# A change to a kernel

A Trainium2 kernel in raw Bass. Each change is traced through the code before it is run; then its result is given, and at the end why.

## The inputs

From the reference program:

~~~python
D_MODEL = 1024
BATCH = 1
SEQ = 1024
DEPTH = 2
N_META = 16
N_A_LAYERS = DEPTH // 2
N_B_LAYERS = DEPTH - N_A_LAYERS
POOL_WINDOWS = (2, 4, 8, 16)
N_POOL_GROUPS = len(POOL_WINDOWS)
POOL_GROUP_DIM = D_MODEL // N_POOL_GROUPS
HEAD_DIM = 64
N_Q_HEADS = D_MODEL // HEAD_DIM
N_KV_HEADS = max(1, N_Q_HEADS // 8)
GROUP = N_Q_HEADS // N_KV_HEADS
ATTN_DIM = N_Q_HEADS * HEAD_DIM
KV_DIM = N_KV_HEADS * HEAD_DIM
WINDOW = 128
BLOCK = 128
N_BUCKETS = 32
MAX_DISTANCE = 128
D_FF = (((8 * D_MODEL + 2) // 3 + 255) // 256) * 256
EPS = 1e-6
PAD_FRONT = (-N_META) % BLOCK
DEPTH_2 = 1
D_MIX = D_MODEL
D_A = D_MIX // 2
D_B = D_MIX - D_A
HEAD_A = 64
G_A = D_A // HEAD_A
HEAD_B = 64
H_B = D_B // HEAD_B
CHUNK = 128
DECAY_RANK = 64
ICLR_RANK = 64
LN_EPS = 1e-5
GN_EPS = 64e-5
ALPHA = (2 * DEPTH_2) ** 0.25
BETA = (8 * DEPTH_2) ** -0.25
N_COLS_A = 3 * D_A
N_COLS_B = 4 * D_B + DECAY_RANK + ICLR_RANK
N_COLS = N_COLS_A + N_COLS_B
_drawn_inputs = setup_inputs
def setup_inputs(seed=0):
    out = dict(first_inputs(seed))
    for name, value in second_inputs(seed + 1).items():
        if name != "x":
            out[name + "_2"] = value
    return out
def setup_inputs(seed=0):
    import zlib
    import numpy as np
    out = dict(_drawn_inputs(seed))
    spreads = {}
    factors = {'b_k': 24.984,
     'b_q': 3.522,
     'sinks': 8.0,
     'ln_v_g_2': 6.254,
     'ln_v_b_2': 28.554,
     'w_up_2': 4.854,
     'k_k_2': 25.876,
     'gn_g_2': 8.0,
     'gn_b_2': 42.921,
     'ln_b_2': 2.858,
     'b_spatial_2': 3.606}
    for name, (base, spread) in spreads.items():
        noise = np.random.default_rng([zlib.crc32(name.encode()), seed]).standard_normal(out[name].shape)
        drawn = base * np.exp(spread * noise) if base else spread * noise
        out[name] = __import__('jax').numpy.asarray(drawn.astype(out[name].dtype))
    for name, factor in factors.items():
        out[name] = (out[name] * factor).astype(out[name].dtype)
    return out
~~~

## The kernel

This version passes the check below. Parts that the changes do not touch are left out, as marked.

~~~python
import concourse.bass as bass
from concourse import mybir
from contextlib import ExitStack, contextmanager
f32 = mybir.dt.float32
f32r = mybir.dt.float32r
ALU = mybir.AluOpType
ACT = mybir.ActivationFunctionType
P = 128
D = 1024
KC = D // P
SEQ = 1024
META = 16
NT = SEQ // P
TOK = META + SEQ
FF = 2816
NQ = FF // P
# ... lines 17 to 21 left out
PAD = P - META
NEG = -1e30
TILES_META = [(0, META)] + [(META + P * i, P) for i in range(NT)]
TILES_SEQ = [(P * i, P) for i in range(NT)]
SLICES_META = [(0, 348), (348, 346), (694, 346)]
SLICES_SEQ = [(0, 512), (512, 512)]
# ... lines 28 to 45 left out
DA = 512
GA = DA // HD
COLS_A = 3 * DA
NB = 17
# ... lines 50 to 111 left out
class Builder:
    def __init__(self, nc, ctx, ins, out):
        self.nc, self.ctx, self.ins, self.out = nc, ctx, ins, out
# ... lines 115 to 117 left out
        self.Y = self.sb(ctx, "Y", [P, NT + 1, D])
        self.res = [nc.dram_tensor(f"residual{i}", [TOK, D], f32, kind="Internal").ap() for i in range(4)]
    def sb(self, ctx, name, shape, dt=f32, side="left"):
        return ctx.enter_context(self.nc.sbuf_tensor(name, shape, dt, side=side))
    def ps(self, ctx, name, shape, dt=f32):
        return ctx.enter_context(self.nc.psum_tensor(name, shape, dt))
# ... lines 124 to 139 left out
    def alloc_x(self, ctx, name, tokens, side="left"):
        self.XH = self.sb(ctx, name + "XH", [P, KC, tokens], f32r, side)
        self.XL = self.sb(ctx, name + "XL", [P, KC, tokens], f32r, side)
# ... lines 143 to 149 left out
def pool_stage(b):
    nc, ins = b.nc, b.ins
    G = len(POOLS)
    with b.stage() as ctx:
        cst = b.sb(ctx, "pool_constants", [P, C_HOT])
        xin = b.sb(ctx, "xin", [P, 3, D])
        junk = b.sb(ctx, "sq_junk", [P, D])
        xn = b.sb(ctx, "xn", [P, 3, D])
        gpre = b.sb(ctx, "gpre", [P, D])
        scale = b.sb(ctx, "pool_scale_rows", [P, D])
        wraw = b.sb(ctx, "wraw", [P, 2 * G, 256])
        wH = b.sb(ctx, "wH", [P, 2 * G, 256], f32r)
        wL = b.sb(ctx, "wL", [P, 2 * G, 256], f32r)
# ... lines 163 to 172 left out
        N = len(TILES_META)
        with nc.Block() as block:
            @block.sync
            def _(sp):
                for t, (_, r) in enumerate(TILES_META):
                    if t >= 3:
                        sp.wait_ge(s_xn, t - 2)
                    src = ins["meta_tokens"] if t == 0 else ins["x"][0, P * (t - 1):P * t, :]
# ... lines 181 to 191 left out
            def _(act):
                act.wait_ge(s_eps, 1)
                def square(t):
                    r = TILES_META[t][1]
                    act.wait_ge(loaded[t % 3], 16 * (t // 3 + 1))
                    act.activation(junk[0:r], xin[0:r, t % 3], ACT.Square, accum_out=ss[0:r, t:t + 1]).then_inc(s_ss, 1)
                    act.wait_ge(s_ss, t + 1)
                    act.activation(sd[0:r, t:t + 1], ss[0:r, t:t + 1], ACT.Sqrt, bias=b.eps[0:r], scale=1.0 / D).then_inc(s_sd, 1)
                for t in range(N + 1):
# ... lines 201 to 204 left out
                    if t == 0:
                        act.wait_ge(s_w, 16)
                        act.activation(wH[:, :, :], wraw[:, :, :], ACT.Copy).then_inc(s_wh, 1)
# ... lines 208 to 214 left out
            def _(dve):
                dve.wait_ge(s_cst, 48)
                def norm(t):
# ... lines 218 to 223 left out
                    dve.scalar_tensor_tensor(xn[0:r, t % 3], xin[0:r, t % 3], rs[0:r, t:t + 1], gpre[0:r], ALU.mult, ALU.mult).then_inc(s_xn, 1)
                for t in range(N + 3):
# ... lines 226 to 228 left out
                    if t == 0:
                        dve.wait_ge(s_wh, 1)
                        dve.tensor_tensor(wL[:, :, :], wraw[:, :, :], wH[:, :, :].bitcast(f32), ALU.subtract).then_inc(s_wl, 1)
# ... lines 232 to 238 left out
                    if 2 <= t < N + 2:
                        k, r = t - 2, TILES_META[t - 2][1]
                        dve.wait_ge(s_mx, k + 1)
                        dve.tensor_tensor(b.Y[0:r, k], mx[0:r, k % 2], scale[0:r], ALU.mult).then_inc(s_y, 1)
            @block.tensor
            def _(pe):
                pe.wait_ge(s_cst, 48)
                for t in range(N + 1):
# ... lines 247 to 261 left out
                    if t >= 1:
# ... lines 263 to 267 left out
                        for g in range(G):
                            for i in range(2):
                                c = 2 * g + i
                                o = mx[0:r, k % 2, 256 * g:256 * (g + 1)]
                                pe.matmul(o, pH[:, k % 2, c, 0:r], wH[:, c], start=(i == 0), stop=False)
                                pe.matmul(o, pL[:, k % 2, c, 0:r], wH[:, c], start=False, stop=False)
                                last = pe.matmul(o, pH[:, k % 2, c, 0:r], wL[:, c], start=False, stop=(i == 1))
                        last.then_inc(s_mx, 1)
class Tail:
    STEPS = 5
    def __init__(self, b, ctx, name, tiles, residual, store, post_gain, pre_gain=None, modulate=None, cols=None,
                 ready=None, junk=None, loads=2, slots=2):
        self.b, self.tiles, self.residual, self.store = b, tiles, residual, store
        self.post_gain, self.pre_gain, self.modulate = post_gain, pre_gain, modulate
        self.loads, self.slots, self.N = loads, slots, len(tiles)
        self.cols = cols or (lambda t: slice(tiles[t][0], tiles[t][0] + tiles[t][1]))
        self.ready = ready or (lambda eng, t: None)
        self.rx = b.sb(ctx, name + "rx", [P, loads, D])
        self.junk = junk if junk is not None else b.sb(ctx, name + "junk", [P, D])
        self.xn = b.sb(ctx, name + "xn", [P, 2, D])
        self.gpost = b.sb(ctx, name + "gpost", [P, D])
        self.gpre = b.sb(ctx, name + "gpre", [P, D]) if pre_gain is not None else None
        self.scale = b.sb(ctx, name + "scale", [P, D]) if modulate else None
        self.shift = b.sb(ctx, name + "shift", [P, D]) if modulate else None
        self.st = b.sb(ctx, name + "st", [P, 6, 9])
        self.tp = b.ps(ctx, name + "tp", [P, slots, KC, P])
        names = [f"rx{i}" for i in range(loads)] + ["gains", "ss1", "sd1", "r1", "xg", "x", "ss2", "sd2", "r2", "xn", "tp", "xh", "xl", "stored"]
        self.s = {n: b.sem(ctx, name + n) for n in names}
    def load_gains(self, sp):
        s = self.s["gains"]
        sp.dma_start(self.gpost[:, :], rows_of(self.post_gain)).then_inc(s, 16)
        self.gains = 16
        if self.gpre is not None:
            sp.dma_start(self.gpre[:, :], rows_of(self.pre_gain)).then_inc(s, 16)
            self.gains += 16
        if self.modulate:
            sp.dma_start(self.scale[:, :], rows_of(self.modulate[0])).then_inc(s, 16)
            sp.dma_start(self.shift[:, :], rows_of(self.modulate[1])).then_inc(s, 16)
            self.gains += 32
    def load(self, sp, t):
        r = self.tiles[t][1]
        if t >= self.loads:
            sp.wait_ge(self.s["x"], t - self.loads + 1)
        sp.dma_start(self.rx[0:r, t % self.loads], self.residual(t)).then_inc(self.s[f"rx{t % self.loads}"], 16)
    def keep(self, sp, t):
        c, r = self.tiles[t]
        sp.wait_ge(self.s["x"], t + 1)
        sp.dma_start(self.store[c:c + r, :], self.b.Y[0:r, t]).then_inc(self.s["stored"], 16)
    def sync(self, sp):
        ahead = self.loads - 1
        for t in range(ahead):
            self.load(sp, t)
        for t in range(self.N):
            if t + ahead < self.N:
                self.load(sp, t + ahead)
# ... lines 323 to 334 stand in the diff
        act.wait_ge(self.s[total], t + 1)
        act.activation(st[0:r, row + 1, t:t + 1], st[0:r, row, t:t + 1], ACT.Sqrt, bias=self.b.eps[0:r], scale=1.0 / D).then_inc(self.s[root], 1)
    def scalar(self, act, k):
        s = self.s
        if k < self.N:
            self.ready(act, k)
            self._square(act, k, 0, "ss1", "sd1")
        if 0 <= k - 2 < self.N and not self.modulate:
            act.wait_ge(s["x"], k - 1)
            self._square(act, k - 2, 3, "ss2", "sd2")
        if 0 <= k - 3 < self.N:
            t = k - 3
            act.wait_ge(s["tp"], t + 1)
            act.activation(self.b.XH[:, :, self.cols(t)], self.tp[:, t % self.slots, :, 0:self.tiles[t][1]], ACT.Copy).then_inc(s["xh"], 1)
    def vector(self, dve, k):
        s, st, Y, xn = self.s, self.st, self.b.Y, self.xn
        if k == 0:
            dve.wait_ge(s["gains"], self.gains)
        if k < self.N:
            t, r = k, self.tiles[k][1]
            self.ready(dve, t)
            dve.wait_ge(s["sd1"], t + 1)
            dve.reciprocal(st[0:r, 2, t:t + 1], st[0:r, 1, t:t + 1]).then_inc(s["r1"], 1)
            dve.wait_ge(s["r1"], t + 1)
            dve.scalar_tensor_tensor(Y[0:r, t], Y[0:r, t], st[0:r, 2, t:t + 1], self.gpost[0:r], ALU.mult, ALU.mult).then_inc(s["xg"], 1)
        lag = self.slots + 2
        if 0 <= k - lag < self.N:
            t = k - lag
            r, o = self.tiles[t][1], self.cols(t)
            dve.wait_ge(s["xh"], t + 1)
            dve.tensor_tensor(self.b.XL[:, :, o], self.tp[:, t % self.slots, :, 0:r], self.b.XH[:, :, o].bitcast(f32), ALU.subtract).then_inc(s["xl"], 1)
        if 0 <= k - 2 < self.N:
            t = k - 2
            r = self.tiles[t][1]
            if self.modulate:
                dve.wait_ge(s["x"], t + 1)
# ... lines 371 to 388 stand in the diff
        if t >= self.slots:
            pe.wait_ge(self.s["xl"], t - self.slots + 1)
        for f in range(KC):
            last = pe.transpose(self.tp[:, t % self.slots, f, 0:r], self.xn[0:r, t % 2, f * P:(f + 1) * P], self.b.ident[0:r, 0:r])
        last.then_inc(self.s["tp"], 1)
def post_stage(b, name, tiles, residual, store, post_gain, pre_gain=None, **more):
    with b.stage() as ctx:
        tail = Tail(b, ctx, name, tiles, residual, store, post_gain, pre_gain, loads=3, **more)
        with b.nc.Block() as block:
# ... lines 398 to 405 left out
            def _(act):
                for k in range(tail.N + tail.STEPS):
                    tail.scalar(act, k)
            @block.vector
            def _(dve):
                for k in range(tail.N + tail.STEPS):
                    tail.vector(dve, k)
            @block.tensor
# ... lines 414 to 440 stand in the diff
            return wgu[:, bass.ds(NQ + q, 1)].rearrange("p c k f -> p (c k) f")
        def down_src(q):
            return wdn[bass.ds(q * P, P), :]
        with nc.Block() as block:
            @block.sync
            def _(sp):
# ... lines 447 to 453 left out
                def down(q):
                    sp.wait_ge(s["dlo"], q)
                    sp.dma_start(raw[:, 2].rearrange("p k f -> p (k f)"), down_src(q)).then_inc(s["rd"], 16)
                gate_up(0, first=True)
                gate_up(1)
                with sp.Fori(0, NQ - 2) as q:
                    gate_up(q + 2)
# ... lines 461 to 469 stand in the diff
                    if wait_slot:
                        act.wait_ge(s["unit"], (q - 1) * NS)
                    act.wait_ge(s["rg"], 16 * q + 16)
                    act.activation(wH[:, slot, 0], raw[:, 0], ACT.Copy).then_inc(s["ghi"], 1)
                    act.wait_ge(s["ru"], 16 * q + 16)
                    act.activation(wH[:, slot, 1], raw[:, 1], ACT.Copy).then_inc(s["uhi"], 1)
                def split_down(q, c):
                    act.wait_ge(s["down"], (q - c) * NTL)
                    act.wait_ge(s["rd"], 16 * q + 16)
                    act.activation(dH[:, c], raw[:, 2].rearrange("p k f -> p (k f)"), ACT.Copy).then_inc(s["dhi"], 1)
                def unit(q, n, slot, c, first=False):
# ... lines 481 to 483 left out
                    act.wait_ge(s["unit"], u + 1)
                    if not first:
                        act.wait_ge(s["mul"], u - 1)
                    act.activation(sg[:, i, 0:w], gu[:, i, 0, 0:w], ACT.Silu).then_inc(s["silu"], 1)
                    act.wait_ge(s["mul"], u + 1)
                    act.activation(hH[:, slot, c, c0:c0 + w], hf[:, i, 0:w], ACT.Copy).then_inc(s["hh"], 1)
                def step(g, slot, first=False, final=False):
                    for c in range(2):
                        q = 2 * g + c
                        if not (final and c == 1):
                            split_gate_up(q + 1, (c + 1) % 2, wait_slot=not (first and c == 0))
# ... lines 495 to 499 left out
                step(0, 0, first=True)
                with act.Fori(0, (NG - 3) // 2) as j:
                    step(2 * j + 1, 1)
                    step(2 * j + 2, 0)
                step(NG - 2, 1)
# ... lines 505 to 510 stand in the diff
                    dve.wait_ge(s["ghi"], q + 1)
                    dve.tensor_tensor(wL[:, slot, 0], raw[:, 0], wH[:, slot, 0].bitcast(f32), ALU.subtract).then_inc(s["glo"], 1)
                    dve.wait_ge(s["uhi"], q + 1)
                    dve.tensor_tensor(wL[:, slot, 1], raw[:, 1], wH[:, slot, 1].bitcast(f32), ALU.subtract).then_inc(s["ulo"], 1)
# ... lines 515 to 517 left out
                def unit(q, n, slot, c):
                    c0, w = slices[n]
                    u = q * NS + n
                    i = (c * NS + n) % 2
                    dve.wait_ge(s["silu"], u + 1)
# ... lines 523 to 529 stand in the diff
                        y = b.Y[0:r, t, 512 * half:512 * (half + 1)]
# ... lines 531 to 536 stand in the diff
                        if not (final and c == 1):
                            split_gate_up(q + 1, (c + 1) % 2)
                        if not first:
                            split_down(q - 2, c)
                        for n in range(NS):
# ... lines 542 to 546 left out
                dve.sem_inc(s["acc"], ND)
                step(0, 0, first=True)
                with dve.Fori(0, (NG - 3) // 2) as j:
                    step(2 * j + 1, 1)
                    step(2 * j + 2, 0)
                step(NG - 2, 1)
# ... lines 553 to 559 stand in the diff
                    for c in range(2):
                        q = 2 * g + c
                        pe.wait_ge(s["ulo"], q + 1)
                        for n, (c0, w) in enumerate(slices):
                            i = (c * NS + n) % 2
# ... lines 565 to 567 left out
                            for j in range(2):
                                o = gu[:, i, j, 0:w]
                                for k in range(KC):
                                    xh, xl = b.XH[:, k, c0:c0 + w], b.XL[:, k, c0:c0 + w]
                                    pe.matmul(o, wH[:, c, j, k], xh, start=(k == 0), stop=False)
# ... lines 573 to 579 stand in the diff
                        t, half = i // 2, i % 2
                        t0, r = tiles[t]
                        o = dn[0:r, (slot * ND + i) % 4]
                        pe.wait_ge(s["acc"], (g + 1) * ND + i - 3)
                        for c in range(2):
                            hh, hl = hH[:, slot, c, t0:t0 + r], hL[:, slot, c, t0:t0 + r]
                            wh, wl = (w[:, c, 512 * half:512 * (half + 1)] for w in (dH, dL))
                            pe.matmul(o, hh, wh, start=(c == 0), stop=False)
# ... lines 588 to 593 stand in the diff
                    down(2 * j, 0)
                    gate_up(2 * j + 2, 0)
                    down(2 * j + 1, 1)
                gate_up(NG - 2, 1)
# ... lines 598 to 604 stand in the diff
    def gpsimd(self, pool):
        pass
    def scalar(self, act):
        pass
    def vector(self, dve, m):
        pass
    def tensor(self, pe, m):
        pass
def project_features(b, name, chunks, small, evac_act, evac_dve=None, raws=3, guests=()):
# ... lines 614 to 619 left out
    with b.stage() as ctx:
        raw = b.sb(ctx, name + "raw", [P, raws, KC, P])
        wH = b.sb(ctx, name + "wH", [P, 2, KC, P], f32r)
        wL = b.sb(ctx, name + "wL", [P, 2, KC, P], f32r)
        pr = b.ps(ctx, name + "pr", [P, 4, 512])
        s = {n: b.sem(ctx, name + n) for n in ("r0", "r1", "r2", "small", "gained", "hi", "lo", "unit", "act", "dve")}
        with b.nc.Block() as block:
            @block.sync
            def _(sp):
                for dst, src in small:
                    sp.dma_start(dst, src).then_inc(s["small"], 16)
# ... lines 631 to 643 left out
            def _(act):
# ... lines 645 to 647 left out
                def split(m):
# ... lines 649 to 651 left out
                    if m >= 2:
                        act.wait_ge(s["unit"], of[m - 2][-1] + 1)
                    act.activation(wH[:, m % 2], raw[:, m % raws], ACT.Copy).then_inc(s["hi"], 1)
                split(0)
                for m in range(M):
                    if m + 1 < M:
                        split(m + 1)
                    for u in of[m]:
                        _, n, c0, w = units[u]
                        act.wait_ge(s["unit"], u + 1)
# ... lines 662 to 667 left out
            def _(dve):
# ... lines 669 to 674 left out
                def split(m):
                    dve.wait_ge(s["hi"], m + 1)
                    dve.tensor_tensor(wL[:, m % 2], raw[:, m % raws], wH[:, m % 2].bitcast(f32), ALU.subtract).then_inc(s["lo"], 1)
# ... lines 678 to 714 left out
def project_tokens(b, name, weights, parts, small, evac, on_act=False, slots=2, raws=3, make_tail=None, order=None, side=None):
    order = order or list(range(parts))
    LAG = 3
    with b.stage() as ctx:
        raw = b.sb(ctx, name + "raw", [P, raws, 2, 512])
        wH = b.sb(ctx, name + "wH", [P, slots, KC, 512], f32r)
        wL = b.sb(ctx, name + "wL", [P, slots, KC, 512], f32r)
        pr = b.ps(ctx, name + "pr", [P, 4, 512])
        s = {n: b.sem(ctx, name + n) for n in ("r0", "r1", "r2", "small", "hi", "lo", "unit", "out")}
        src = weights.rearrange("(k p) f -> p k f", p=P)
        tail = make_tail(ctx, lambda eng, t: eng.wait_ge(s["out"], (parts - 1) * NT + t + 1)) if make_tail else None
# ... lines 726 to 831 left out
    def sync(self, sp, m):
        ins, table = self.b.ins, self.table
        if m == 0:
            sp.dma_start(self.rel[0:32, :], ins["rel_bias"]).then_inc(self.s_in, 16)
            sp.dma_start(self.hot[:, :], ins["cst"][0:33, C_HOT:C_HOT + self.W]).then_inc(self.s_in, 16)
            sp.dma_start(self.sinks[:, :], rows_of(ins["sinks"][0])).then_inc(self.s_in, 16)
        if m == 3:
            sp.wait_ge(self.s_ge, 1)
            sp.dma_start(table, self.g[:, :].rearrange("h (o w) -> h o w", o=1).broadcast_to([HEADS, P, self.W])).then_inc(self.s_out, 16)
        if m == 7:
            sp.wait_ge(self.s_out, 16)
            skew = bass.AP(tensor=table.tensor, offset=P - 1, ap=[[self.W - 1, P], [P * self.W, HEADS], [1, 2 * P]])
            sp.dma_start(self.bias_rows[:, :, :], skew).then_inc(self.s_read, 16)
        if m > 7 and m == self.end:
            sp.wait_ge(self.s_read, 16)
    def gpsimd(self, pool):
        pool.memset(self.rel[32:33, :], NEG).then_inc(self.s_neg, 1)
        pool.wait_ge(self.s_neg, 1)
    def tensor(self, pe, m):
        if m == 1:
            pe.wait_ge(self.s_in, 48)
            pe.wait_ge(self.s_neg, 1)
            pe.matmul(self.pb[:, 0:self.W], self.rel[:, :], self.hot[:, :], start=True, stop=True).then_inc(self.s_g, 1)
    def vector(self, dve, m):
        if m == 1:
            dve.wait_ge(self.s_g, 1)
            dve.tensor_copy(self.g[:, :], self.pb[:, 0:self.W]).then_inc(self.s_ge, 1)
class AdaGuest(Guest):
    def __init__(self, b, ctx, rows, end):
        self.b, self.rows, self.end = b, rows, end
        Y = b.Y[:, :, :].rearrange("p t d -> p (t d)")
        self.acc = Y[:, 0:3 * D]
# ... lines 864 to 870 left out
        ins, s = self.b.ins, self.s
# ... lines 872 to 885 left out
    def gpsimd(self, pool):
        pool.memset(self.acc, 0.0).then_inc(self.s["zero"], 1)
        pool.memset(self.ones[:, :], 1.0).then_inc(self.s["zero"], 1)
    def scalar(self, act):
        act.wait_ge(self.s["c"], 16)
        act.activation(self.cs[:, :], self.cc[:, :], ACT.Silu).then_inc(self.s["cs"], 1)
    def vector(self, dve, m):
        s = self.s
        if 1 <= m <= KC:
            k = m - 1
            if k == 0:
                dve.wait_ge(s["cs"], 1)
                dve.wait_ge(s["bias"], 16)
            dve.wait_ge(s[f"w{k % 2}"], 16 * (k // 2 + 1))
            if k:
                dve.wait_ge(s["sum"], k)
            dve.scalar_tensor_tensor(self.acc, self.w[k % 2], self.cs[:, k:k + 1], self.acc, ALU.mult, ALU.add).then_inc(s["sum"], 1)
        if m == self.end:
            for c in range(6):
                dve.wait_ge(s["mm"], c + 1)
                dve.tensor_scalar(self.w[0][0:1, 512 * c:512 * (c + 1)], self.pm[:, c % 2], 1.0 if c // 2 == 1 else 0.0, None, ALU.add).then_inc(s["row"], 1)
    def tensor(self, pe, m):
        s = self.s
        if m == self.end:
            pe.wait_ge(s["zero"], 2)
            pe.wait_ge(s["sum"], KC)
            for c in range(6):
                if c >= 2:
                    pe.wait_ge(s["row"], c - 1)
                pe.matmul(self.pm[:, c % 2], self.ones[:, :], self.acc[:, 512 * c:512 * (c + 1)], start=True, stop=True).then_inc(s["mm"], 1)
# ... lines 916 to 922 left out
    def sync(self, sp, m):
        if m == 4:
            sp.wait_ge(self.kv, self.keys)
            sp.wait_ge(self.s["zero"], 3)
            sp.dma_start(self.KT[HD:P, 0, :], self.KT[0:HD, 0, :]).then_inc(self.s["dup"], 16)
            sp.dma_start(self.KT[0:HD, 1, :], self.KT[HD:P, 1, :]).then_inc(self.s["dup"], 16)
        if m == 8:
            sp.wait_ge(self.s["dup"], 32)
    def gpsimd(self, pool):
        zero = self.s["zero"]
        pool.memset(self.KT[0:HD, 0, 0:PAD], 0.0).then_inc(zero, 1)
        pool.wait_ge(zero, 1)
        pool.memset(self.KT[HD:P, 1, 0:PAD], 0.0).then_inc(zero, 1)
        pool.wait_ge(zero, 2)
        pool.memset(self.VT[:, 0:PAD], 0.0).then_inc(zero, 1)
        pool.wait_ge(zero, 3)
    def tensor(self, pe, m):
        if m == 4:
            pe.wait_ge(self.kv, self.keys + 3)
            pe.wait_ge(self.s["zero"], 3)
        if 4 <= m < 7:
            if m > 4:
                pe.wait_ge(self.s["moved"], m - 4)
            for i in range(3):
                t = 3 * (m - 4) + i
                last = pe.transpose(self.tv[:, i], self.VT[:, P * t:P * (t + 1)], self.b.ident[:, :])
            last.then_inc(self.s["turned"], 1)
    def vector(self, dve, m):
        if 4 <= m < 7:
            dve.wait_ge(self.s["turned"], m - 3)
            dve.tensor_copy(self.V[:, 3 * (m - 4):3 * (m - 3), :], self.tv[:, 0:3]).then_inc(self.s["moved"], 1)
def attention_stage(b, KT, V, QT, bias_rows, sinks):
# ... lines 955 to 957 left out
    with b.stage() as ctx:
# ... lines 959 to 963 left out
        tp = b.ps(ctx, "attn_tp", [P, 2, 4, P])
        op = b.ps(ctx, "op", [P, 2, 512])
        s = {n: b.sem(ctx, "attn_" + n) for n in ("qk", "max", "nm", "dm", "exp", "es", "den", "rd", "pn", "tp", "pT", "pv", "xh", "xl", "mask")}
        U = NT * NP
        LAST = U + 4
        WARM = 4
        def unit(u):
            return order[u // NP], u % NP, (u % NP) // (NP // KVH)
        with nc.Block() as block:
            @block.tensor
            def _(pe):
                for k in range(LAST):
# ... lines 976 to 986 left out
                    if 2 <= k < U + 2:
# ... lines 988 to 994 left out
                        last.then_inc(s["tp"], 1)
# ... lines 996 to 1007 left out
            def _(dve):
                for k in range(LAST):
                    if k < U:
# ... lines 1011 to 1019 left out
                        for e in range(2):
                            h = 2 * p + e
                            dve.tensor_tensor_reduce(out=lg[:, k % 3, e], in0=qk[:, k % 2, e, 0:2 * P], in1=bias_rows[:, h], scale=1.0, scalar=sinks[:, h:h + 1],
                                                     op0=ALU.add, op1=ALU.max, accum_out=m[:, i, e:e + 1]).then_inc(s["max"], 1)
# ... lines 1024 to 1026 left out
                    if 1 <= k < U + 1:
# ... lines 1028 to 1030 left out
                        dve.tensor_tensor(den[:, i], es[:, i], rsum[:, i], ALU.add).then_inc(s["den"], 1)
# ... lines 1032 to 1043 left out
            def _(act):
                for k in range(1, LAST):
                    if k < U + 1:
# ... lines 1047 to 1049 left out
                        if u >= 4:
                            act.wait_ge(s["tp"], u - 3)
# ... lines 1052 to 1056 left out
                    if 2 <= k < U + 2:
                        u = k - 2
                        act.wait_ge(s["tp"], u + 1)
                        if u >= 2:
                            act.wait_ge(s["pv"], u - 1)
                        act.activation(pT[:, u % 2], tp[:, u % 2], ACT.Copy).then_inc(s["pT"], 1)
                    if 3 <= k < U + 3:
                        u = k - 3
# ... lines 1065 to 1079 stand in the diff
        with b.stage() as c2:
            VT = b.sb(c2, "VT", [P, P * (NT + 1)])
            bq = b.sb(c2, "bq", [P, KC])
            bq8 = b.sb(c2, "bq8", [P, KC])
# ... lines 1084 to 1096 left out
            def evac(act, m, n, c0, w, bank, _, u):
                cols = slice(P + c0, P + c0 + w) if c0 < SEQ else slice(PAD, P)
                if m == 0:
                    act.activation(KT[0:HD, 0, cols], bank[0:HD], ACT.Identity, bias=bk[0:HD]).then_inc(kvg.kv, 1)
                    act.activation(KT[HD:P, 1, cols], bank[HD:P], ACT.Identity, bias=bk[HD:P]).then_inc(kvg.kv, 1)
                    act.wait_ge(kvg.kv, 2 * n + 2)
                    return None
                if m == 1:
                    act.activation(VT[:, cols], bank, ACT.Identity, bias=bv[:, :]).then_inc(kvg.kv, 1)
# ... lines 1106 to 1122 left out
class SpatialGate:
# ... lines 1124 to 1131 left out
        self.st = b.sb(ctx, "ln_st", [P, 5, NT * GA])
        self.vm = b.ps(ctx, "vm", [P, 4, 512])
        self.s = {n: b.sem(ctx, "gmlp_" + n) for n in ("in", "mask", "eps", "sq", "sd", "vn", "mm", "o", "ug", "chain")}
    def sync(self, sp):
        ins, s_in = self.b.ins, self.s["in"]
        sp.dma_start(self.gv[:, :], rows_of(ins["ln_v_g_2"].rearrange("g d -> (g d)"))).then_inc(s_in, 16)
        sp.dma_start(self.bv[:, :], rows_of(ins["ln_v_b_2"].rearrange("g d -> (g d)"))).then_inc(s_in, 16)
        sp.dma_start(self.ws[:, :, :], ins["w_spatial_2"]).then_inc(s_in, 16)
        sp.dma_start(self.bs[:, :], ins["b_spatial_2"]).then_inc(s_in, 16)
    def gpsimd(self, pool):
        s = self.s
        pool.memset(self.eps[:, :], 1e-5).then_inc(s["eps"], 1)
        pool.wait_ge(s["chain"], 3)
        pool.tensor_tensor(self.sq[:, :, :], self.V, self.V, ALU.mult).then_inc(s["sq"], 1)
        pool.wait_ge(s["in"], 64)
        pool.affine_select(out=self.ws[:, :, :], in_=self.ws[:, :, :], compare_op=ALU.is_ge, fill=0.0, base=0,
                           pattern=[[0, GA], [1, P]], channel_multiplier=-1).then_inc(s["mask"], 1)
    def scalar(self, act, c):
        if c == 1:
            act.wait_ge(self.s["eps"], 1)
            act.wait_ge(self.s["chain"], 4)
            act.activation(self.st[:, 3], self.st[:, 2], ACT.Sqrt, bias=self.eps[:, :], scale=1.0 / HD).then_inc(self.s["sd"], 1)
    def vector(self, dve, c, out):
        s, st, U, V = self.s, self.st, self.U, self.V
        grp = lambda x: x.rearrange("p t (g d) -> p (t g) d", d=HD)
        row = lambda x, i: x[:, i].rearrange("p (g o) -> p g o", o=1).broadcast_to([P, NT * GA, HD])
        tiles = lambda x: x[:, :].rearrange("p (o f) -> p o f", o=1).broadcast_to([P, NT, DA])
# ... lines 1159 to 1182 left out
    def tensor(self, pe):
        s = self.s
        pe.wait_ge(s["mask"], 1)
        pe.wait_ge(s["vn"], 1)
        for g in range(GA):
            if g >= 4:
                pe.wait_ge(s["o"], g - 3)
            pe.matmul(self.vm[:, g % 4], self.ws[:, g], self.V[:, :, HD * g:HD * (g + 1)], start=True, stop=True).then_inc(s["mm"], 1)
def gmlp_stage(b):
    U = b.Y[:, 0:4].rearrange("p a (t f) -> p (a t) f", f=DA)
    V = b.Y[:, 4:8].rearrange("p a (t f) -> p (a t) f", f=DA)
    with b.stage() as ctx:
        G = b.sb(ctx, "G", [P, NT, DA])
        def evac(act, c, t, bank):
            dst, f = ((V, ACT.Gelu_apprx_tanh), (U, ACT.Gelu_apprx_tanh), (G, ACT.Silu))[c]
            return act.activation(dst[:, t], bank, f)
        project_tokens(b, "w_in_a_", b.ins["w_in_2"], 3, [], evac, on_act=True, slots=1, order=[1, 0, 2], side=SpatialGate(b, ctx, U, V, G))
class KeepGuest(Guest):
    def __init__(self, b, ctx, out_a):
        self.b, self.out_a, self.kept = b, out_a, b.sem(ctx, "out_a_kept")
    def sync(self, sp, m):
        if m == 2:
            sp.dma_start(self.out_a, self.b.Y[:, 0:4].rearrange("p a (t f) -> p (a t) f", f=DA)).then_inc(self.kept, 16)
        if m == NB:
            sp.wait_ge(self.kept, 16)
def recurrent_inputs(b, PB, out_a):
    ins = b.ins
# ... lines 1210 to 1234 left out
def recurrent_gates(b, PB, kk, ab, bv, lw):
    nc, ins = b.nc, b.ins
    r, k, v, gate = (PB[:, 4 * i:4 * i + 4] for i in range(4))
    with b.stage() as ctx:
# ... lines 1239 to 1241 left out
        cols = b.sb(ctx, "gate_cols", [P, 5, 4])
# ... lines 1243 to 1253 left out
        first = {n: units.index((n, 0)) for n in ("norm", "decay", "back", "rate", "bonus")}
# ... lines 1255 to 1358 left out
def recurrence_stage(b, PB, kk, ab, lw):
    nc, ins = b.nc, b.ins
    LV = 6
    r, k, v = (PB[:, 4 * i:4 * i + 4] for i in range(3))
    with b.stage() as ctx:
# ... lines 1364 to 1408 left out
        def rows(i):
            return slice(HD * i, HD * (i + 1))
# ... lines 1411 to 1418 left out
        def slot(t, l):
            return (t * (LV - 1) + l) % 2
        with nc.Block() as block:
# ... lines 1422 to 1548 left out
            def _(pe):
# ... lines 1550 to 1556 left out
                def chain(t, seg):
# ... lines 1558 to 1582 left out
                    if seg in (1, 2):
# ... lines 1584 to 1591 left out
                        left, name = (ab, "rb") if seg == 1 else (k, "rk")
# ... lines 1593 to 1690 left out
def recurrent_output(b, PB, bv):
    nc, ins = b.nc, b.ins
    y, gate = PB[:, 0:4], PB[:, 12:16]
    with b.stage() as ctx:
# ... lines 1695 to 1698 left out
        cols = b.sb(ctx, "gn_cols", [P, 2, 4])
# ... lines 1700 to 1780 left out
def join_stage(b, PB, out_a):
    nc = b.nc
    gate = PB[:, 12:16]
    with b.stage() as ctx:
        a = b.sb(ctx, "out_a_in", [P, 2, DA])
        tp = b.ps(ctx, "join_tp", [P, 2, 4, P])
        s_a = [b.sem(ctx, f"join_a{i}") for i in range(2)]
        s_tp, s_h, s_l, s_gh, s_gl = (b.sem(ctx, "join_" + n) for n in ("tp", "h", "l", "gh", "gl"))
        with nc.Block() as block:
# ... lines 1790 to 1805 left out
            def _(act):
                for t in range(NT):
# ... lines 1808 to 1811 left out
                    act.activation(b.XH[:, 0:4, P * t:P * (t + 1)], tp[:, t % 2], ACT.Copy).then_inc(s_h, 1)
            @block.vector
            def _(dve):
                for t in range(NT):
                    if t % 2 == 0:
                        c = t // 2
                        dve.wait_ge(s_gh, c + 1)
                        dve.tensor_tensor(b.XL[:, 4 + c], gate[:, c], b.XH[:, 4 + c].bitcast(f32), ALU.subtract).then_inc(s_gl, 1)
                    dve.wait_ge(s_h, t + 1)
                    o = (slice(None), slice(0, 4), slice(P * t, P * (t + 1)))
                    dve.tensor_tensor(b.XL[o], tp[:, t % 2], b.XH[o].bitcast(f32), ALU.subtract).then_inc(s_l, 1)
class FinalTail:
    STEPS = 3
    ALPHA = 2 ** 0.25
    def __init__(self, b, ctx, x, out, ready):
        self.b, self.x, self.out, self.ready = b, x, out, ready
        self.rx = b.sb(ctx, "fin_x", [P, 2, D])
# ... lines 1829 to 1832 left out
        self.st = b.sb(ctx, "fin_st", [P, NT, 2, 6])
        self.mv = b.sb(ctx, "fin_mv", [P, NT, 2])
        self.sd = b.sb(ctx, "fin_sd", [P, 3, NT])
        self.s = {n: b.sem(ctx, "fin_" + n) for n in ("x0", "x1", "gb", "eps", "z", "st", "mv", "sd", "rs", "shift", "c", "n", "o", "out")}
    def load_gains(self, sp):
        sp.dma_start(self.g[:, :], rows_of(self.b.ins["ln_g_2"])).then_inc(self.s["gb"], 16)
        sp.dma_start(self.be[:, :], rows_of(self.b.ins["ln_b_2"])).then_inc(self.s["gb"], 16)
    def sync(self, sp):
        s = self.s
        for t in range(NT + 3):
            if t < NT:
                if t >= 2:
                    sp.wait_ge(s["z"], t - 1)
                sp.dma_start(self.rx[:, t % 2], self.x[P * t:P * (t + 1), :]).then_inc(s[f"x{t % 2}"], 16)
            if t >= 3:
                u = t - 3
                sp.wait_ge(s["o"], u + 1)
                sp.dma_start(self.out[0, P * u:P * (u + 1), :], self.b.Y[:, u]).then_inc(s["out"], 16)
        sp.wait_ge(s["out"], 16 * NT)
    def gpsimd(self, pool):
        s, Y = self.s, self.b.Y
        pool.memset(self.eps[:, :], 1e-5).then_inc(s["eps"], 1)
        pool.wait_ge(s["gb"], 32)
        for t in range(NT):
            pool.wait_ge(s["n"], t + 1)
            pool.tensor_tensor(Y[:, t], Y[:, t], self.be[:, :], ALU.add).then_inc(s["o"], 1)
    def scalar(self, act, k):
        s = self.s
        if k == 0:
            act.wait_ge(s["eps"], 1)
        if k < NT:
            act.wait_ge(s["mv"], k + 1)
            act.activation(self.sd[:, 0, k:k + 1], self.mv[:, k, 1:2], ACT.Sqrt, bias=self.eps[:, :]).then_inc(s["sd"], 1)
        if 1 <= k < NT + 1:
            t = k - 1
            act.wait_ge(s["shift"], t + 1)
            act.activation(self.z[:, t % 3], self.z[:, t % 3], ACT.Identity, bias=self.sd[:, 2, t:t + 1], scale=self.sd[:, 1, t:t + 1]).then_inc(s["c"], 1)
    def vector(self, dve, k):
        s, z, sd = self.s, self.z, self.sd
        if k < NT:
# ... lines 1873 to 1876 left out
            dve.scalar_tensor_tensor(z[:, k % 3], self.rx[:, k % 2], self.ALPHA, self.b.Y[:, k], ALU.mult, ALU.add).then_inc(s["z"], 1)
            dve.wait_ge(s["z"], k + 1)
            for h in range(2):
                dve.bn_stats(self.st[:, k, h], z[:, k % 3, 512 * h:512 * (h + 1)]).then_inc(s["st"], 1)
            dve.wait_ge(s["st"], 2 * k + 2)
            dve.bn_aggr(self.mv[:, k], self.st[:, k].rearrange("p a b -> p (a b)")).then_inc(s["mv"], 1)
        if 2 <= k < NT + 2:
# ... lines 1884 to 1887 left out
            dve.tensor_tensor(self.b.Y[:, t], z[:, t % 3], self.g[:, :], ALU.mult).then_inc(s["n"], 1)
        if k < NT:
            dve.wait_ge(s["sd"], k + 1)
            dve.reciprocal(sd[:, 1, k:k + 1], sd[:, 0, k:k + 1]).then_inc(s["rs"], 1)
            dve.wait_ge(s["rs"], k + 1)
# ... lines 1893 to 1909 stand in the diff
        bv = b.Y[:, 0:4]
        lw = b.Y[:, 4:8].rearrange("p a (t f) -> p (a t) f", f=DA)
        recurrent_gates(b, PB, kk, ab, bv, lw)
        recurrence_stage(b, PB, kk, ab, lw)
        recurrent_output(b, PB, bv)
    with ExitStack() as right:
# ... lines 1916 to 1919 left out
        project_tokens(b, "w_out_", ins["w_out_2"], 2, [(gate_rows, rows_of(gate))],
                       lambda dve, c, t, bank: dve.tensor_tensor(b.Y[:, t, 512 * c:512 * (c + 1)], bank, gate_rows[:, 512 * c:512 * (c + 1)], ALU.mult),
                       make_tail=lambda ctx, ready: FinalTail(b, ctx, x4, b.out, ready))
def program(nc, ins, out):
    with ExitStack() as ctx:
        b = Builder(nc, ctx, ins, out)
        meta, x = ins["meta_tokens"], ins["x"]
        with ExitStack() as first:
# ... lines 1928 to 1938 stand in the diff
    nc = bacc.Bacc("TRN2", target_bir_lowering=False, num_devices=1)
    arrays = {f"in_{n}": a for n, a in lay_out(inputs).items()}
    ins = {n[3:]: nc.dram_tensor(n, a.shape, mybir.dt.from_np(a.dtype), kind="ExternalInput").ap() for n, a in arrays.items()}
    out = nc.dram_tensor("out", (1, SEQ, D), f32, kind="ExternalOutput").ap()
# ... lines 1943 to 1945 left out
~~~

## The check

Each version is built for the chip and then run in the instruction-level simulator with its race detector on. The run must end, and the outputs must be finite and agree with the reference within bounds. A version can fail by a data race, a semaphore race, a deadlock, NaN or inf, wrong values, a read of memory that it has not written, or a refusal by the build. The simulator fills memory that was never written with NaN and refuses most reads of bytes that still belong to an earlier tile. The race detector takes semaphore waits and drains, with what follows from them, as order. Queue order serves between TensorE's matmuls and transposes, except in the row-tile case below; on another engine it does not order a compute instruction's write after an earlier compute instruction's read, whatever the distance. It also counts as data races, when nothing orders them, two engines on one PSUM bank and 32-partition quadrant, reads included; two matmuls from different row tiles of one tiling mode into one bank and quadrant; and two Pool instructions in which different Q7 cores both read or both write the same 16 partitions, the cores being counted from each operand's start partition. A wait on an engine's compute instruction covers its earlier compute instructions. Most reads of SBUF or PSUM bytes last written under another tensor's name are refused, padding included.

## Change 1, to the kernel above

~~~diff
--- before.py
+++ after.py
@@ -323,12 +323,23 @@
             self.keep(sp, t)
         sp.wait_ge(self.s["stored"], 16 * self.N)
     def gpsimd(self, pool):
-        s, Y = self.s, self.b.Y
-        for t in range(self.N):
-            r = self.tiles[t][1]
-            pool.wait_ge(s[f"rx{t % self.loads}"], 16 * (t // self.loads + 1))
-            pool.wait_ge(s["xg"], t + 1)
-            pool.tensor_tensor(Y[0:r, t], Y[0:r, t], self.rx[0:r, t % self.loads], ALU.add).then_inc(s["x"], 1)
+        s, Y, xn = self.s, self.b.Y, self.xn
+        for k in range(self.N + 2):
+            if k < self.N:
+                t, r = k, self.tiles[k][1]
+                pool.wait_ge(s[f"rx{t % self.loads}"], 16 * (t // self.loads + 1))
+                pool.wait_ge(s["xg"], t + 1)
+                pool.tensor_tensor(Y[0:r, t], Y[0:r, t], self.rx[0:r, t % self.loads], ALU.add).then_inc(s["x"], 1)
+            if k >= 2 and self.gpre is None:
+                t = k - 2
+                r = self.tiles[t][1]
+                pool.wait_ge(s["r2"], t + 1)
+                if self.modulate:
+                    pool.tensor_tensor(xn[0:r, t % 2], xn[0:r, t % 2], self.shift[0:r], ALU.add).then_inc(s["xn"], 1)
+                else:
+                    if t >= 2:
+                        pool.wait_ge(s["tp"], t - 1)
+                    pool.tensor_scalar(xn[0:r, t % 2], Y[0:r, t], self.st[0:r, 5, t:t + 1], None, ALU.mult).then_inc(s["xn"], 1)
     def _square(self, act, t, row, total, root):
         r, st = self.tiles[t][1], self.st
         act.activation(self.junk[0:r], self.b.Y[0:r, t], ACT.Square, accum_out=st[0:r, row, t:t + 1]).then_inc(self.s[total], 1)
@@ -371,18 +382,14 @@
                 if t >= 2:
                     dve.wait_ge(s["tp"], t - 1)
                 dve.tensor_tensor(xn[0:r, t % 2], Y[0:r, t], self.scale[0:r], ALU.mult).then_inc(s["r2"], 1)
-                dve.wait_ge(s["r2"], t + 1)
-                dve.tensor_tensor(xn[0:r, t % 2], xn[0:r, t % 2], self.shift[0:r], ALU.add).then_inc(s["xn"], 1)
             else:
                 dve.wait_ge(s["sd2"], t + 1)
                 dve.reciprocal(st[0:r, 5, t:t + 1], st[0:r, 4, t:t + 1]).then_inc(s["r2"], 1)
-                dve.wait_ge(s["r2"], t + 1)
-                if t >= 2:
-                    dve.wait_ge(s["tp"], t - 1)
                 if self.gpre is not None:
+                    dve.wait_ge(s["r2"], t + 1)
+                    if t >= 2:
+                        dve.wait_ge(s["tp"], t - 1)
                     dve.scalar_tensor_tensor(xn[0:r, t % 2], Y[0:r, t], st[0:r, 5, t:t + 1], self.gpre[0:r], ALU.mult, ALU.mult).then_inc(s["xn"], 1)
-                else:
-                    dve.tensor_scalar(xn[0:r, t % 2], Y[0:r, t], st[0:r, 5, t:t + 1], None, ALU.mult).then_inc(s["xn"], 1)
     def tensor(self, pe, t):
         r = self.tiles[t][1]
         pe.wait_ge(self.s["xn"], t + 1)
@@ -414,27 +421,30 @@
             def _(pe):
                 for t in range(tail.N):
                     tail.tensor(pe, t)
-def ffn_stage(b, name, layer, tiles, slices):
+def ffn_stage(b, name, layer, tiles, slices, make_tail):
     nc, ins = b.nc, b.ins
     NS, NTL = len(slices), len(tiles)
     ND = 2 * NTL
     NG = NQ // 2
+    LAG = 7
     WMAX = max(w for _, w in slices)
     wgu = ins["w_gate_up"][layer].rearrange("c p k f -> p c k f")
     wdn = ins["w_down"][layer]
     with b.stage() as ctx:
         raw = b.sb(ctx, name + "raw", [P, 3, KC, P])
-        wH = b.sb(ctx, name + "wH", [P, 2, 2, KC, P], f32r)
-        wL = b.sb(ctx, name + "wL", [P, 2, 2, KC, P], f32r)
         dH = b.sb(ctx, name + "dH", [P, 2, D], f32r)
         dL = b.sb(ctx, name + "dL", [P, 2, D], f32r)
         hH = b.sb(ctx, name + "hH", [P, 2, 2, TOK], f32r)
         hL = b.sb(ctx, name + "hL", [P, 2, 2, TOK], f32r)
         sg = b.sb(ctx, name + "sg", [P, 2, WMAX])
         hf = b.sb(ctx, name + "hf", [P, 2, WMAX])
-        gu = b.ps(ctx, name + "gu", [P, 2, 2, 512])
         dn = b.ps(ctx, name + "dn", [P, 4, 512])
+        with ExitStack() as early:
+            wH = b.sb(early, name + "wH", [P, 2, 2, KC, P], f32r)
+            wL = b.sb(early, name + "wL", [P, 2, 2, KC, P], f32r)
+            gu = b.ps(early, name + "gu", [P, 2, 2, 512])
         s = {n: b.sem(ctx, name + n) for n in ("rg", "ru", "rd", "ghi", "uhi", "dhi", "glo", "ulo", "dlo", "unit", "silu", "mul", "hh", "hl", "down", "acc", "zero")}
+        tail = make_tail(ctx, lambda eng, t: eng.wait_ge(s["acc"], NG * ND + 2 * t + 2))
         def gate_src(q):
             return wgu[:, bass.ds(q, 1)].rearrange("p c k f -> p (c k) f")
         def up_src(q):
@@ -461,9 +471,13 @@
                     down(q)
                 down(NQ - 2)
                 down(NQ - 1)
+                sp.wait_ge(s["unit"], NQ * NS)
+                tail.load_gains(sp)
+                tail.sync(sp)
             @block.gpsimd
             def _(pool):
                 pool.memset(b.Y[:, 0:NTL, :], 0.0).then_inc(s["zero"], 1)
+                tail.gpsimd(pool)
             @block.scalar
             def _(act):
                 def split_gate_up(q, slot, wait_slot=True):
@@ -505,6 +519,8 @@
                 step(NG - 1, 0, final=True)
                 split_down(NQ - 2, 0)
                 split_down(NQ - 1, 1)
+                for k in range(NTL + tail.STEPS):
+                    tail.scalar(act, k)
             @block.vector
             def _(dve):
                 def split_gate_up(q, slot):
@@ -523,7 +539,7 @@
                     dve.tensor_tensor(hf[:, i, 0:w], sg[:, i, 0:w], gu[:, i, 1, 0:w], ALU.mult).then_inc(s["mul"], 1)
                     dve.wait_ge(s["hh"], u + 1)
                     dve.tensor_tensor(hL[:, slot, c, c0:c0 + w], hf[:, i, 0:w], hH[:, slot, c, c0:c0 + w].bitcast(f32), ALU.subtract).then_inc(s["hl"], 1)
-                def adds(g, par):
+                def adds(g, par, final=False):
                     for i in range(ND):
                         t, half = i // 2, i % 2
                         r = tiles[t][1]
@@ -531,6 +547,8 @@
                         dve.wait_ge(s["down"], g * ND + i + 1)
                         dve.wait_ge(s["acc"], g * ND + i + 1)
                         dve.tensor_tensor(y, dn[0:r, (par * ND + i) % 4], y, ALU.add).then_inc(s["acc"], 1)
+                        if final and half == 1:
+                            tail.vector(dve, t)
                 def step(g, slot, first=False, final=False):
                     for c in range(2):
                         q = 2 * g + c
@@ -553,7 +571,9 @@
                 step(NG - 1, 0, final=True)
                 split_down(NQ - 2, 0)
                 split_down(NQ - 1, 1)
-                adds(NG - 1, 0)
+                adds(NG - 1, 0, final=True)
+                for k in range(NTL, NTL + tail.STEPS):
+                    tail.vector(dve, k)
             @block.tensor
             def _(pe):
                 def gate_up(g, slot, first=False):
@@ -573,7 +593,7 @@
                                     pe.matmul(o, wH[:, c, j, k], xl, start=False, stop=False)
                                     last = pe.matmul(o, wL[:, c, j, k], xh, start=False, stop=(k == KC - 1))
                             last.then_inc(s["unit"], 1)
-                def down(g, slot):
+                def down(g, slot, final=False):
                     pe.wait_ge(s["dlo"], 2 * g + 2)
                     pe.wait_ge(s["hl"], (2 * g + 2) * NS)
                     for i in range(ND):
@@ -588,6 +608,8 @@
                             pe.matmul(o, hh, wl, start=False, stop=False)
                             last = pe.matmul(o, hl, wh, start=False, stop=(c == 1))
                         last.then_inc(s["down"], 1)
+                        if final and half == 1 and t >= LAG:
+                            tail.tensor(pe, t - LAG)
                 gate_up(0, 0, first=True)
                 with pe.Fori(0, (NG - 3) // 2) as j:
                     gate_up(2 * j + 1, 1)
@@ -598,7 +620,9 @@
                 down(NG - 3, 0)
                 gate_up(NG - 1, 0)
                 down(NG - 2, 1)
-                down(NG - 1, 0)
+                down(NG - 1, 0, final=True)
+                for t in range(NTL - LAG, NTL):
+                    tail.tensor(pe, t)
 class Guest:
     def sync(self, sp, m):
         pass
@@ -1065,15 +1089,11 @@
                         n, p, _ = unit(u)
                         act.wait_ge(s["pv"], u + 1)
                         act.activation(b.XH[:, p, P * n:P * (n + 1)], op[:, u % 2, 0:P], ACT.Copy).then_inc(s["xh"], 1)
-def layer1_mixer(b, residual_in, residual_out, x1, ada_rows):
+def layer1_mixer(b, residual_out, x1, ada_rows):
     ins = b.ins
     with b.stage() as ctx:
         KT = b.sb(ctx, "KT", [P, KVH, P * (NT + 1)])
         V = b.sb(ctx, "V", [P, NT + 1, P])
-        def rows(src):
-            return lambda t: src[TILES_META[t][0]:TILES_META[t][0] + TILES_META[t][1], :]
-        post_stage(b, "p1", TILES_META, rows(residual_in), residual_out, ins["norm_ffn_post"][0],
-                   cols=lambda t: slice(P * (t - 1), P * t) if t else slice(SEQ, TOK))
         QT = b.sb(ctx, "QT", [P, KC, SEQ])
         bias_rows = b.sb(ctx, "bias_rows", [P, HEADS, 2 * P])
         sinks = b.sb(ctx, "sinks_rows", [P, HEADS])
@@ -1893,17 +1913,15 @@
             dve.scalar_tensor_tensor(sd[:, 2, k:k + 1], self.mv[:, k, 0:1], -1.0, sd[:, 1, k:k + 1], ALU.mult, ALU.mult).then_inc(s["shift"], 1)
     def tensor(self, pe, t):
         pass
-def second_block(b, x3, x4, ada_rows):
+def second_block(b, x4, ada_rows, right):
     nc, ins = b.nc, b.ins
-    shift, scale1, gate = (ada_rows[0, D * i:D * (i + 1)] for i in range(3))
+    gate = ada_rows[0, 2 * D:3 * D]
     out_a = nc.dram_tensor("out_a", [P, NT, DA], f32, kind="Internal").ap()
-    with ExitStack() as right:
-        b.alloc_x(right, "b2", SEQ, "right")
-        post_stage(b, "p3", TILES_SEQ, lambda t: x3[P * t:P * (t + 1), :], x4, ins["norm_ffn_post"][1], modulate=(scale1, shift))
-        gmlp_stage(b)
-        left = ExitStack()
-        PB = b.sb(left, "PB", [P, NB, SEQ])
-        recurrent_inputs(b, PB, out_a)
+    gmlp_stage(b)
+    left = ExitStack()
+    PB = b.sb(left, "PB", [P, NB, SEQ])
+    recurrent_inputs(b, PB, out_a)
+    right.close()
     with ExitStack() as ctx:
         kk = b.sb(ctx, "kk", [P, 4, SEQ])
         ab = b.sb(ctx, "ab", [P, 4, SEQ])
@@ -1928,11 +1946,16 @@
             b.alloc_x(first, "b1", TOK, "right")
             pool_stage(b)
             post_stage(b, "p0", TILES_META, lambda t: meta if t == 0 else x[0, P * (t - 1):P * t, :], b.res[0], ins["norm_mix_post"][0], ins["norm_ffn_pre"][0])
-            ffn_stage(b, "f0", 0, TILES_META, SLICES_META)
+            ffn_stage(b, "f0", 0, TILES_META, SLICES_META, lambda ctx, ready: Tail(
+                b, ctx, "p1", TILES_META, lambda t: b.res[0][TILES_META[t][0]:TILES_META[t][0] + TILES_META[t][1], :], b.res[1], ins["norm_ffn_post"][0],
+                cols=lambda t: slice(P * (t - 1), P * t) if t else slice(SEQ, TOK), ready=ready))
             ada_rows = nc.dram_tensor("ada_rows", [1, 3 * D], f32, kind="Internal").ap()
-            layer1_mixer(b, b.res[0], b.res[1], b.res[2], ada_rows)
-            ffn_stage(b, "f1", 1, TILES_SEQ, SLICES_SEQ)
-        second_block(b, b.res[2], b.res[3], ada_rows)
+            layer1_mixer(b, b.res[1], b.res[2], ada_rows)
+            x3, x4 = b.res[2], b.res[3]
+            shift, scale1 = (ada_rows[0, D * i:D * (i + 1)] for i in range(2))
+            ffn_stage(b, "f1", 1, TILES_SEQ, SLICES_SEQ, lambda ctx, ready: Tail(
+                b, ctx, "p3", TILES_SEQ, lambda t: x3[P * t:P * (t + 1), :], x4, ins["norm_ffn_post"][1], modulate=(scale1, shift), ready=ready))
+            second_block(b, x4, ada_rows, first)
 def kernel(**inputs):
     import concourse.bacc as bacc
     from concourse.bass_utils import run_bass_kernel_spmd
~~~

### Trace

1. The diff, in order.
- `Tail.gpsimd`: the Pool engine still adds the residual (`x`). Two trips later, when `gpre is None`, it also makes `xn[t % 2]` and increments `xn`.
- `Tail.vector`: the shift add, the gainless `tensor_scalar` and their waits leave VectorE. VectorE keeps the `scale` multiply, the reciprocal and the `gpre` form.
- `ffn_stage`: `make_tail` and `LAG = 7` are added. `wH`, `wL` and `gu` sit in an `early` stack closed before the tail allocates, and `dn` now precedes `gu`.
- sync: waits `unit >= NQ * NS`, then `load_gains` and `tail.sync`. gpsimd runs `tail.gpsimd` after the memset. scalar runs `tail.scalar` after `split_down(NQ - 1, 1)`.
- vector: the final `adds` calls `tail.vector(dve, t)` after each tile's second half, with the remaining steps afterwards.
- tensor: the final `down` calls `tail.tensor(pe, t - LAG)` for `t >= LAG`, with the last LAG tiles afterwards.
- `layer1_mixer` and `second_block` lose p1 and p3. `second_block` uses b1's XH/XL and closes `right`. `program` is rewired.

2. Space and aliasing. `wH` and `wL` are each 2·2·8·128·4 = 16384 B, 32768 together.
 - The f0 tail is rx 8192, junk 4096, xn 8192, gpost 4096 and st 216, or 24792 B, which fits in the freed bytes.
 - The f1 tail adds scale and shift (8192) for 32984 B, 216 beyond them.
 - The f1 sum is Y 36864, X 66560, raw 12288, dH/dL 16384, hH/hL 33280, sg/hf 8192 and tail 32984: 206552 B, plus the small constants on lines left out. Against about 212800 B, about 6200 B remain for those.
 - PSUM: `tp` is 2·8·128·4 = 8192 B, four banks, exactly `gu`'s; `dn` holds the other four.

3. Can a tail write land on `wH` or `wL` while they are read? `sp.wait_ge(s["unit"], NQ * NS)` puts the loads after the last gate/up matmul, and that matmul follows VectorE's splits through `ulo`. ACT writes `junk` only after `ready`, which needs final adds that follow the last `down` work. For `tp` over `gu`, the first transpose waits for `xn`, which depends on `acc` and so on VectorE work issued after its last read of `gu`. ACT's Silu reads precede `mul`. These orders hold.

4. Pool form. For t=0 at k=2, the Pool waits `r2 >= 1`. In the modulated form this follows VectorE's multiply, and VectorE had waited for `gains`, so `shift` is present. In the plain form, `st[.,5,t]` is covered by `r2`, and the `tp >= t-1` wait protects `xn[t % 2]`. Y[t] was written by the Pool itself, and `r2` follows `x >= t+1`. All operands start at partition 0 in SBUF, so each core keeps its own partitions and no PSUM is touched.

5. The `ready` count. `acc` starts with `sem_inc(s["acc"], ND)`. After the final round's add i it stands at ND + (NG-1)·ND + i + 1 = NG·ND + i + 1. For i = 2t+1 that is NG·ND + 2t + 2, equal to the wait.

6. Do the engines make progress in the final round? Let B = NG·ND.
 - PE, item i: `pe.wait_ge(s["acc"], (g + 1) * ND + i - 3)` is `acc >= B + i - 3`.
 - PE, first transpose: `t >= LAG` means t=7, after item i=15.
 - VectorE: adds i=2t and 2t+1, then `tail.vector(t)`.
 - ACT: `scalar(0)`, `scalar(1)` and so on. `scalar(k)` squares tile k, then tile k-2 if not modulated, then from k=3 waits `tp >= k-2`.

7. First trips.
 - t=0: adds 0 and 1 give acc = B+2. ACT `scalar(0)` gives sd1=1. VectorE `vector(0)` passes once gains arrive and gives xg=1. The Pool gives x=1.
 - t=1: acc = B+4, sd1=2.
 - t=2: acc = B+6, sd1=3. VectorE handles tile 0 for r2: modulated after `x >= 1`; plain after `sd2 >= 1` from ACT `scalar(2)`. The Pool makes xn=1.
 - t=3: acc = B+8. ACT `scalar(3)` squares tile 3 first (sd1=4), tile 1 in the plain form, and then reaches `act.wait_ge(s["tp"], t + 1)` with t=0, so it needs tp >= 1. VectorE `vector(3)` needs sd1 >= 4 and for tile 1 x >= 2 or sd2 >= 2, all of which arrive.

8. Middle trip, t=4. VectorE adds i=8 and 9, giving acc = B+10, and calls `vector(4)`. Its first wait is `sd1 >= 5`, which comes from ACT `scalar(4)`. ACT is still inside `scalar(3)`, waiting for tp >= 1. Even without that wait, `lag = self.slots + 2` = 4 makes `vector(4)` wait `xh >= 1`, which needs the same transpose.

9. Can PE reach `tail.tensor(0)`? Item 12 needs acc >= B+9 and item 13 needs B+10; both are met. Item 14, tile 7's first half, needs acc >= B+11. VectorE has supplied B+10 and its next add, i=10, stands behind `vector(4)`. The first transpose is behind item 15, which needs B+12. The `dn` slots permit only four outstanding items, and nothing else increments `acc`.

10. Is some tick miscounted? `acc` was confirmed by `ready` in step 5 and by the adds' own wait: `g * ND + i + 1` is the value after the previous round's add i. The PE wait means that add i-4 is done, matching `% 4` of `dn`. ND is 18 in f0 and 16 in f1, so item 14 exists in both. The cycle is PE item 14 → VectorE add 10 → `vector(4)` → ACT `scalar(4)` → ACT `scalar(3)`'s tp wait → PE transpose 0 → PE item 15 → item 14. In-order issue on each engine makes it independent of timing.

11. Remaining places. f0 uses `b.res[0]`, which p0 stored and waited for through `stored`. With loads=2, `sync` loads t=2 after x >= 1, sound. b1's XH is 1024 B larger across both halves than b2's; recurrent_inputs holds Y 36864 + X 66560 + PB 69632 + project 24576 (raws=2) = 197632 B, with its own tensors, on lines left out, not counted. `right.close()` empties the stack, so the outer exit has nothing left to close. Consumers of the wider XH in `recurrent_inputs` are left out.

12. Weighing. The aliasing and the Pool handoffs are closed by waits. The certain fault is met first in f0's last down round: PE waits for an eleventh final add, VectorE waits on ACT, and ACT waits for a transpose that PE placed two items later. The forecast is a run that stops with all three waiting, before any output is written.

Verdict before the run: it deadlocks (chance of passing: 3 in 100).

### Result

The version deadlocked.

~~~text
DeadlockException: Deadlock detected!
simulate(): machine quiescent with 57 timeline(s) still parked — deadlock:
  core 0 I-1124: parked on SemWait { wait: SyncWait { sync_type: semaphore, id: 159, ant_name: Some("p1x"), wait_mode: sem_ge_imm, wait_value: Some(5), wait_reg: None }, receive_overhead_ns: 0 }
  core 0 I-1161: parked on SemWait { wait: SyncWait { sync_type: semaphore, id: 158, ant_name: Some("p1xg"), wait_mode: sem_ge_imm, wait_value: Some(5), wait_reg: None }, receive_overhead_ns: 35 }
  core 0 I-1557: parked on SemWait { wait: SyncWait { sync_type: semaphore, id: 164, ant_name: Some("p1tp"), wait_mode: sem_ge_imm, wait_value: Some(1), wait_reg: None }, receive_overhead_ns: 8 }
[cut]
~~~

## Trying a fix

Steps 8 to 10 found this: `p1tp` >= 1 is ACT's wait in `scalar(3)`, and `p1xg` and `p1x` >= 5 are the Pool's and sync's waits on tile 4. The cut message omits PE. `LAG = 7` needs at most 6; the same line serves f1.

~~~diff
--- before.py
+++ after.py
@@ -427,5 +427,5 @@
     ND = 2 * NTL
     NG = NQ // 2
-    LAG = 7
+    LAG = 5
     WMAX = max(w for _, w in slices)
     wgu = ins["w_gate_up"][layer].rearrange("c p k f -> p c k f")
~~~

`vector(k)` needs transpose k-4, now behind item 2k+3, which waits for B+2k; VectorE has already supplied B+2k+2. Transpose t needs `vector(t + 2)`, whose adds need only item 2t+5, before item 2t+11. Both layers keep that margin, and counts stay unchanged. The build already accepted the allocations. The remaining risk is a race or wrong value in later stages, especially f1's modulated Pool path or left-out consumers of the wider `XH`. Chance of passing: 85 in 100.

The patched version passed the check.

The run confirms that `LAG = 5` removes the deadlock in both layers and that the printed totals fit; the patched version was not run on a chip. It cures the fault: transpose 0 moves from after item 15 to after item 11. The formulas 2t+15 and 2t+11, and item 2k+3 in the try, hold only for transposes woven into the loop. With `LAG = 5` those are tiles 0 to 3 in f0 and 0 to 2 in f1, and the later transposes still follow the last item. The patch gives up at most two tiles of `down` work ahead of a transpose and nothing else of the change. By count 6 would also do, with no margin, but it was not run.

## Why change 1 failed

The code decides this case: it is a cycle of semaphore waits among engines that each issue in order. VectorE's adds free the `dn` slots, and the woven `tail.vector(dve, k)` needs transpose k-4. PE must therefore place that transpose no later than the last item that the adds before `vector(k)` allow.

`post_stage` was safe in the passing kernel because its PE loop held only transposes, and VectorE had no adds to feed back to PE. A chip would hang too: unsatisfiable semaphore waits are a hang cause the Trainium skill's page on debugging hangs names.

The trace in hindsight. The forecast was right. Steps 7 to 9 decided it, and step 10 closed the cycle.

Step 3 is false where it says `ready` needs "final adds that follow the last `down` work". For tile 0 it needs B+2, adds 0 and 1, which follow only items 0 and 1 of that round. The `junk` write is still ordered, since PE issues the last gate/up matmuls before those items.

Step 8 is inexact where it calls `sd1 >= 5` the first wait of `vector(4)`. `self.ready(dve, t)` comes first and waits for `acc` >= B+10, which is already met, so `sd1` is the first wait that blocks.

The byte totals of step 2 recount correctly. The patched version settles, for the checker, the space left for constants and the wider XH in `recurrent_inputs`, both of which rested on left-out lines.

To carry over. When a pipelined tail is woven into a loop with a slot ring, count, for each cross-engine result that the tail waits for, how many items the producing engine can issue before that wait. Compare that with the position of the instruction that produces the result. Here transpose 0 stood after item 15, while ten adds and four `dn` slots allow items only up to 13.
